# A change to a kernel

A Trainium2 kernel in raw Bass. Each change is traced through the code before it is run; then its result is given, and at the end why.

## The inputs

From the reference program:

~~~python
D_MODEL = 1024
BATCH = 1
SEQ = 256
DEPTH = 2
CHUNK = 64
N_MIXERS = 4
Q_BLOCK = 128
EPS = 1e-6
GMLP_CHUNK = 128
GMLP_WIDTH = 1024
GMLP_GROUPS = 8
GMLP_GROUP_DIM = GMLP_WIDTH // GMLP_GROUPS
DIFF_HEADS = 8
DIFF_HEAD_DIM = 64
DIFF_V_DIM = 2 * DIFF_HEAD_DIM
FOX_HEADS = 16
FOX_HEAD_DIM = 64
RNN_WIDTH = 1280
RNN_BLOCKS = 16
RNN_BLOCK_DIM = RNN_WIDTH // RNN_BLOCKS
RNN_CONV = 4
RGLRU_C = 8.0
D_FF = 2816
FFN_CONV = 3
REL_BUCKETS = 32
REL_MAX_DIST = 128
N_A = (DEPTH - 0 + N_MIXERS - 1) // N_MIXERS
N_B = (DEPTH - 1 + N_MIXERS - 1) // N_MIXERS
N_C = (DEPTH - 2 + N_MIXERS - 1) // N_MIXERS
N_D = (DEPTH - 3 + N_MIXERS - 1) // N_MIXERS
DEPTH_2 = 1
D_MIX = D_MODEL
MLA_HEADS = 8
MLA_NOPE = 64
MLA_ROPE = 32
MLA_V = 64
MLA_Q_RANK = 384
MLA_KV_RANK = 256
ROPE_BASE = 10000.0
MOBA_HEADS = 8
MOBA_HEAD_DIM = 64
MOBA_BLOCK = 256
MOBA_TOPK = 3
FFN_RES = 0.5
NEG_INF = -1e30
D_IN = sum(IN_SPLITS)
D_CAT = MLA_HEADS * MLA_V + MOBA_HEADS * MOBA_HEAD_DIM
def setup_inputs(seed=0):
    out = dict(first_inputs(seed))
    for name, value in second_inputs(seed + 1).items():
        if name != "x":
            out[name + "_2"] = value
    return out
def setup_inputs(seed=0):
    import zlib
    import numpy as np
    out = dict(_drawn_inputs(seed))
    spreads = {}
    factors = {'ffn_conv_b': 4.255,
     'ffn1_norm_2': 8.0,
     'mix_norm_2': 8.0,
     'mla_q_norm_2': 8.0,
     'mla_kv_norm_2': 8.0,
     'ffn2_norm_2': 23.134,
     'final_norm_2': 7.412}
    for name, (base, spread) in spreads.items():
        noise = np.random.default_rng([zlib.crc32(name.encode()), seed]).standard_normal(out[name].shape)
        drawn = base * np.exp(spread * noise) if base else spread * noise
        out[name] = __import__('jax').numpy.asarray(drawn.astype(out[name].dtype))
    for name, factor in factors.items():
        out[name] = (out[name] * factor).astype(out[name].dtype)
    return out
~~~

## The kernel

This version passes the check below. Parts that the changes do not touch are left out, as marked.

~~~python
import math
from contextlib import ExitStack
import concourse.bass as bass
from concourse import mybir
F32 = mybir.dt.float32
F32R = mybir.dt.float32r
I32 = mybir.dt.int32
ALU = mybir.AluOpType
ACT = mybir.ActivationFunctionType
AX_X = mybir.AxisListType.X
P = 128
T = 256
TT = T // P
D = 1024
KT = D // P
FF = 2816
NF = FF // P
W = 1024
RAWS = 5
RING = 8
EPS = 1e-6
NEG = -1.0e30
HEADS = 8
# ... lines 24 to 61 left out
def build_program(nc, io):
    with ExitStack() as ctx:
        def sb(name, shape, dt=F32):
            return ctx.enter_context(nc.sbuf_tensor(name, shape, dt))
        def ps(name, shape):
            return ctx.enter_context(nc.psum_tensor(name, shape, F32))
        def sem(name):
            return ctx.enter_context(nc.semaphore(name))
# ... lines 70 to 76 stand in the diff
        c4h = sb("c4_high", [P, T], F32R)
        c4l = sb("c4_low", [P, T], F32R)
# ... lines 79 to 85 stand in the diff
        otk = sb("otk", [P, 2, TT, P])
        dist = sb("dist", [P, SC])
# ... lines 88 to 92 left out
        ones = sb("ones", [P, P])
        diag = big2[:, 0:TT * P].rearrange("p (t q) -> p t q", t=TT)
        rtc = sb("rtc", [P, 4])
        stdc = sb("stdc", [P, 4])
        eps = sb("eps", [P, 1])
# ... lines 98 to 104 stand in the diff
        lnsd = sb("lnsd", [P, TT])
        lnr = sb("lnr", [P, TT])
# ... lines 107 to 115 left out
        Y = ps("Y", [P, 4, 512])
        G = ps("G", [P, 4, 512])
        Z, PB = G[:, 2, :], G[:, 3, :]
# ... lines 119 to 130 stand in the diff
        wsT = big3[:, 0:D]
# ... lines 132 to 141 stand in the diff
        CR, rkv = facq[:], rkvs[:]
        csum = big2[:, 0:2 * T].rearrange("p (a t) -> p a t", a=2)
        cdiags = big2[:, 2 * T:4 * T].rearrange("p (i c) -> p i c", i=4)
        relw = otk[:].rearrange("p a b c -> p (a b c)")[0:32, 0:HEADS + REL]
        lamp = otk[:, 1, :, 0:DIFF_D]
# ... lines 147 to 149 left out
        def tok(t):
            return slice(t * P, (t + 1) * P)
        def half(c):
            return slice(c * 512, (c + 1) * 512)
# ... lines 154 to 160 left out
        ld = [sem(f"landed{s}") for s in range(RAWS)]
        hi = sem("high_split")
        lo = sem("low_split")
        used = sem("panels_used")
        x_in = [sem(f"x_in{t}") for t in range(TT)]
        xt_in = [sem(f"xT_in{q}") for q in range(4)]
        g0_in, gn_in, gp_in = sem("gain_first_in"), sem("gain_pre_in"), sem("gain_post_in")
        par_in, cst_in, ws_in, rel_in, pos_in, lam_in, out_sem = (
            sem(n) for n in ("par_in", "cst_in", "ws_in", "rel_in", "pos_in", "lam_in", "out_stored"))
        consts = sem("consts_set")
        x0h, x0l, rs0_r, d0_r, r0_ps, r0_r = (
            sem(n) for n in ("x0_high", "x0_low", "rs0_r", "diag0_r", "spread0", "spread0_r"))
        rs7_r = sem("rs7_r")
        fx_ps, fx_r, fx_T = sem("first_two_ps"), sem("first_two_r"), sem("first_two_turned")
        ws_masked, rowsum_r, off_r = sem("ws_masked"), sem("rowsum_r"), sem("off_r")
        relt_ps, relt_r, rel_wr, rel_rd, bias_r = (
            sem(n) for n in ("relt_ps", "relt_r", "rel_written", "rel_read", "bias_r"))
        pos_r, ang_r, sin_r, tab_r, dist_r = (sem(n) for n in ("pos_r", "ang_r", "sin_r", "tables_r", "dist_r"))
# ... lines 179 to 186 stand in the diff
        v_ps, vg_r, mv_s, lnsd_r, vhat_r, u_sc, u_r, m_r, vp_r, s_r = (
            sem(n) for n in ("v_first", "vg_r", "mean_var", "lnsd_r", "vhat_r", "u_scaled", "u_r", "mixed_r", "vp_r", "s_r"))
        ah, al = sem("a_high_r"), sem("a_low_r")
        v_r, qk_r, sc_r, nm_r, ex_r, at_r, T_r, pt_r, pv_r, ov_r, ss_r, ot_r = (
            sem(n) for n in ("v_r", "qk_r", "scores_r", "negmax_r", "exp_r", "attn_r", "turned", "turned_r",
                             "pv_r", "ov_r", "ss_r", "out_turned"))
        ssd_r, on_r = sem("ssd_r"), sem("on_r")
        cu_r, csq_r, csum_r, cms, cstd, cdiag, cbc, ch_r, cl_r, kr_ps, kr_r = (
            sem(n) for n in ("cu_r", "csq_r", "csum_r", "cms", "cstd", "cdiag", "cbc", "ch_r", "cl_r", "kr_ps", "kr_r"))
        kt_rot, cb_r, qu_ps, qt_r, mk_r, mlav_r = (sem(n) for n in ("kt_rot", "cb_r", "qu_ps", "qt_r", "mk_r", "mlav_r"))
        ku_ps = sem("ku_ps")
        dv, pc, ac = sem("vector_chain"), sem("pool_chain"), sem("scalar_chain")
# ... lines 199 to 210 left out
        def seen_turns(a, m):
            return a if a < HEADS else HEADS + 2 * (a - HEADS) + m
        def gate_up(f):
            return G[:, 2 * (f % 2):2 * (f % 2) + 2, :]
        def head_turned(e):
            return (Y if e < 3 else G)[:, e % 2, 0:T]
        def score_banks(a):
            if a in (7, 13, 14, 15):
                return G[:, 0:2, :]
            return Y[:, 2:4, :] if a < 7 or a in (9, 11) else Y[:, 0:2, :]
        def turned_two(f, m):
            return Y[:, 1 + f, m * T:(m + 1) * T]
        def y_there(b, t, c):
            if t == 1 and c == 1:
                return used, STARTS[b]
            return y_done, 3 * (b - 1) + 2 * t + c + 1
        def sixth(b, t, i):
            return 6 * (b - 1) + 3 * t + i + 1
# ... lines 229 to 233 left out
        def _(sp):
            panels = io["panels"]
            def load(n):
                if n >= RAWS:
                    sp.wait_ge(lo, n - RAWS + 1)
                sp.dma_start(raw[:, n % RAWS, :], panels[n]).then_inc(ld[n % RAWS], 16)
            def gains(b):
                if b > 1:
                    sp.wait_ge(xn_r, 6 * (b - 1))
                sp.dma_start(gN[:], io["gains"][G_PRE + b:G_PRE + b + 1, :].to_broadcast([P, D])).then_inc(gn_in, 16)
                if b in POST:
                    if b > 1:
                        sp.wait_ge(h_r, 4 * (b - 1))
                    sp.dma_start(gP[:], io["gains"][G_POST + b - 1:G_POST + b, :].to_broadcast([P, D]))\
                        .then_inc(gp_in, 16)
            def x_part(q):
                sp.dma_start(xT[:, 2 * q:2 * q + 2, :], io["xT"][:, 2 * q:2 * q + 2, :]).then_inc(xt_in[q], 16)
# ... lines 251 to 254 left out
            x_part(2), x_part(3)
            load(4)
# ... lines 257 to 263 stand in the diff
            sp.dma_start(par[:], io["params"]).then_inc(par_in, 16)
            load(8)
            sp.dma_start(bsrow, io["b_s"].to_broadcast([P, D])).then_inc(ws_in, 16)
            load(9)
            sp.dma_start(posi[:, 0:T], io["pos_row"].to_broadcast([P, T])).then_inc(pos_in, 16)
            sp.dma_start(posi[:, T:T + TT], io["pos_col"]).then_inc(pos_in, 16)
            def table_rows(a):
                src = bass.AP(scratch, P - 1 - 16 * a, [[REL - 1, 16], [16 * REL, HEADS], [1, T]])
                sp.dma_start(bias[16 * a:16 * a + 16, :, P:SC], src).then_inc(rel_rd, 16)
            for n in range(10, PANELS):
# ... lines 274 to 276 left out
                if n == FFN0 + 2:
                    sp.wait_ge(vp_r, 2)
                    sp.wait_ge(rel_wr, 16)
                    sp.dma_start(lamrow.rearrange("p a b -> p (a b)"),
                                 io["lam"].to_broadcast([P, 4 * DIFF_D])).then_inc(lam_in, 16)
                if FFN0 + 18 <= n < FFN0 + 50 and (n - FFN0 - 18) % 4 == 0:
                    table_rows((n - FFN0 - 18) // 4)
                if n == MIX + 24:
                    sp.wait_ge(kr_r, 1)
# ... lines 286 to 288 left out
            for t in range(TT):
                for c in range(2):
                    sp.wait_ge((out0_r, out1_r)[c], t + 1)
                    sp.dma_start(io["out"][tok(t), half(c)], xn[:, t, half(c)]).then_inc(out_sem, 16)
            sp.wait_ge(out_sem, 64)
        @block.gpsimd
        def _(pool):
# ... lines 296 to 301 stand in the diff
            pool.dma_start(scratch_ap.rearrange("e (r c) -> e r c", c=REL),
                           relt[:].unsqueeze(1).to_broadcast([HEADS, 16, REL])).then_inc(rel_wr, 16)
            pool.wait_ge(ws_in, 32)
            g.memset(wsT.rearrange("p (g t) -> p g t", g=KT)[64:128, :, 0:64], 0.0).then_inc(ws_masked, 1)
# ... lines 306 to 308 left out
            ang, turn, tmp = posf[:, 0, 0:T], rot[:], krt[:]
# ... lines 310 to 314 left out
            for bits in (6, 15, 24, None):
                part = rest if bits is None else math.floor(rest * 2.0 ** bits) / 2.0 ** bits
# ... lines 317 to 328 left out
            g.tensor_tensor(dist[:], dist[:], cst[:, K_MASK:K_MASK + SC], ALU.subtract).then_inc(dist_r, 1)
# ... lines 330 to 337 left out
            g.tensor_copy(bias[:, :, 0:P], bias[:, :, SC - P:SC]).then_inc(bias_r, 1)
        @block.scalar
        def _(act):
            s = nc.scalar
            made = [0]
            def upto(last):
                for n in range(made[0], min(last, PANELS - 1) + 1):
                    if n >= RING:
                        act.wait_ge(used, n - RING + 1)
                    act.wait_ge(ld[n % RAWS], 16 * (n // RAWS) + 16)
                    s.copy(WH[:, n % RING, :], raw[:, n % RAWS, :]).then_inc(hi, 1)
                    made[0] = n + 1
# ... lines 350 to 353 left out
            def y_square(b, t, c):
                act.wait_ge(*y_there(b, t, c))
                s.activation(sqj[:, t, half(c)], Y[:, 2 * t + c, :], ACT.Square,
                             accum_out=ss1[:, t, c:c + 1]).then_inc(y_sq, 1)
            def y_root(b, t):
                act.wait_ge(y_sq, quarter(b, t, 1))
                act.wait_ge(yb_r, eighth(b, t))
# ... lines 361 to 377 stand in the diff
            def boundary(b, func):
                base = STARTS[b]
                if b in POST:
# ... lines 381 to 386 left out
                    y_square(b, 1, 0), y_square(b, 1, 1)
# ... lines 388 to 395 stand in the diff
                h_rms(b, 1)
# ... lines 397 to 399 left out
            def final_norm():
                for t in range(TT):
                    h_rms(7, t)
                    act.wait_ge(hg_r, t + 1)
                    act.wait_ge(rs7_r, t + 1)
                    s.activation(xn[:, t, half(0)], xn[:, t, half(0)], ACT.Copy, scale=rs2[:, t:t + 1])\
                        .then_inc(out0_r, 1)
            def first_two(ph, base):
                for t in range(TT):
# ... lines 409 to 412 left out
                    s.copy(first2[:, t, :], G[:, t, :]).then_inc(fx_r, 1)
                    upto(base + 7 + t)
            def share(f, base, left):
                seen = base + (FFN_AT["u", f] if f >= 2 else 2 + f)
                todo = min(seen + RING, PANELS - 1) + 1 - made[0]
                upto(made[0] - 1 + -(-todo // left))
            def lows_out(ph, base, f):
                act.wait_ge(used, base + FFN_AT["u", f] + 1)
                s.copy(lows[:, f % 2, :, :], gate_up(f)[:, :, T:2 * T]).then_inc(lw_r, 1)
            def hidden_high(ph, f):
                act.wait_ge(pr, ph * NF + f + 1)
                s.copy(AH[:, f % KT, :], wc[:, f % 2, 1, 0:T]).then_inc(hh, 1)
# ... lines 425 to 433 left out
            def conv_ffn(ph, base):
                def last_tap(f):
# ... lines 436 to 442 left out
                    for m in range(2):
                        c = c0 + 4 * m
                        last = s.activation(wb[:, f % 2, m, 0:T], src[m], ACT.Identity,
                                            bias=par[:, c + 3:c + 4], scale=par[:, c + 2:c + 3])
# ... lines 447 to 483 left out
            def exps(a):
# ... lines 485 to 488 left out
                for m in range(2):
                    s.activation(wb[:, b, m, 0:P], wa[:, b, m, 0:P], ACT.Exp, bias=nm[:, b, m:m + 1],
                                 accum_out=sm[:, b, m:m + 1])
                    last = s.activation(wb[:, b, m, P:SC], wa[:, b, m, P:SC], ACT.Exp, bias=nm[:, b, 2 + m:3 + m],
                                        accum_out=sm[:, b, 2 + m:3 + m])
# ... lines 494 to 576 left out
            def squares_out(e):
                act.wait_ge(ov_r, e + 1)
                for t in range(TT):
                    last = s.activation(rot[:, t * P:(t + 1) * P], otok[:, t, e, :], ACT.Square,
                                        accum_out=ss[:, t, e:e + 1])
# ... lines 582 to 641 left out
            for t in range(TT):
                s.copy(mobaV[:, t, :], G[:, t, :]).then_inc(v_r, 1)
            upto(B + 9)
            for k, (first, last_) in enumerate(((0, 2), (2, 4), (4, 5))):
                act.wait_ge(cu_r, k + 1)
                s.activation(csq[:, first:last_, :], craw[:, first:last_, :], ACT.Square).then_inc(csq_r, 1)
                if k < 2:
                    upto(B + 11 + 2 * k)
            for k in range(5):
                col = (C_QN + k) if k < 3 else (C_KVN + k - 3)
                s.activation(CH[k], craw[:, k, :], ACT.Copy, scale=par[:, col:col + 1]).then_inc(ch_r, 1)
# ... lines 653 to 655 left out
            s.activation(stdc[:, 0:2], Z[:, 4:6], ACT.Sqrt, bias=eps[:], scale=1.0 / Q_RANK)
            s.activation(stdc[:, 2:4], Z[:, 6:8], ACT.Sqrt, bias=eps[:], scale=1.0 / KV_RANK).then_inc(cstd, 1)
# ... lines 658 to 664 stand in the diff
            turned_out(8, 0), turned_out(8, 1)
            upto(B + 19)
# ... lines 667 to 685 left out
            for t in range(TT):
                s.activation(mlaV[:, t, :], G[:, 1 - t, :], ACT.Copy, scale=rtc[:, 2 + t:3 + t]).then_inc(mlav_r, 1)
# ... lines 688 to 705 left out
        def _(dve):
# ... lines 707 to 709 left out
            def upto(last):
                for n in range(made[0], min(last, PANELS - 1) + 1):
                    dve.wait_ge(hi, n + 1)
                    v.tensor_tensor(WL[:, n % RING, :], raw[:, n % RAWS, :], WH[:, n % RING, :].bitcast(F32),
                                    ALU.subtract).then_inc(lo, 1)
                    made[0] = n + 1
            def y_gained(b, t, c):
# ... lines 717 to 719 left out
                v.tensor_tensor(xn[:, t, half(c)], Y[:, 2 * t + c, :], gP[:, half(c)], ALU.mult).then_inc(yg_r, 1)
            def y_half_mean(b, t):
                v.tensor_scalar(bt1[:, t:t + 1], ss1[:, t, 0:1], 1.0 / D, EPS, ALU.mult, ALU.add).then_inc(yb_r, 1)
            def h_add(b, t):
                dve.wait_ge(y_std, eighth(b, t))
                link(v.reciprocal(rs1[:, t:t + 1], sd1[:, t:t + 1]))
                dve.wait_ge(yg_r, quarter(b, t, 1))
                for c in range(2):
                    v.scalar_tensor_tensor(out=h[:, t, half(c)], in0=xn[:, t, half(c)], scalar=rs1[:, t:t + 1],
                                           in1=h[:, t, half(c)], op0=ALU.mult, op1=ALU.add).then_inc(h_r, 1)
            def h_plus_y(b, t):
                for c in range(2):
# ... lines 732 to 740 stand in the diff
                if t == 0:
                    dve.wait_ge(gn_in, 16 * b)
                for k0, n in PARTS:
                    cols = slice(k0 * P, (k0 + n) * P)
                    v.scalar_tensor_tensor(out=xn[:, t, cols], in0=h[:, t, cols], scalar=rs2[:, t:t + 1],
                                           in1=gN[:, cols], op0=ALU.mult, op1=ALU.mult).then_inc(xn_r, 1)
            def x_low(b, t, i):
                dve.wait_ge(xh_r, sixth(b, t, i))
                v.tensor_tensor(x_rows(1, t, i), turned(t, i), x_rows(0, t, i).bitcast(F32), ALU.subtract)\
                    .then_inc(xl_r, 1)
            def boundary(b):
                base = STARTS[b]
                if b in POST:
                    y_gained(b, 0, 0)
# ... lines 755 to 780 stand in the diff
            def final_norm():
                dve.wait_ge(gn_in, 16 * 7)
                for t in range(TT):
# ... lines 784 to 790 stand in the diff
                    v.scalar_tensor_tensor(out=xn[:, t, half(1)], in0=h[:, t, half(1)], scalar=rs2[:, t:t + 1],
                                           in1=gN[:, half(1)], op0=ALU.mult, op1=ALU.mult).then_inc(out1_r, 1)
            def spread(ap, n):
                return ap.unsqueeze(1).to_broadcast([ap.shape[0], n, ap.shape[1]])
            def share(f, base, left):
                seen = base + (FFN_AT["u", f] if f >= 2 else 2 + f)
                todo = min(seen + RING - 1, PANELS - 1) + 1 - made[0]
                upto(made[0] - 1 + -(-todo // left))
# ... lines 799 to 806 left out
            def hidden_low(ph, f):
                dve.wait_ge(hh, ph * NF + f + 1)
                v.tensor_tensor(AL[:, f % KT, :], wc[:, f % 2, 1, 0:T], AH[:, f % KT, :].bitcast(F32), ALU.subtract)\
                    .then_inc(hl, 1)
            def ffn(ph, base, with_conv):
                upto(base + 8)
                if with_conv:
                    conv_ffn(ph, base)
                else:
# ... lines 816 to 822 stand in the diff
                        for m in range(2):
                            c = c0 + 4 * m + k
                            last = v.scalar_tensor_tensor(
                                out=wb[:, f % 2, m, T - n:T], in0=gate_of(f, m)[:, 0:n], scalar=par[:, c:c + 1],
# ... lines 827 to 832 stand in the diff
                    v.tensor_tensor(wc[:, f % 2, 1, 0:T], wc[:, f % 2, 0, 0:T], wb[:, f % 2, 1, 0:T], ALU.mult)\
                        .then_inc(pr, 1)
                for f in range(NF):
# ... lines 836 to 840 left out
                    if f == NF - 1:
# ... lines 842 to 852 stand in the diff
            def swiglu_ffn(ph, base):
                for f in range(NF):
                    if f >= 2:
                        summed(ph, f)
                        share(f, base, 3)
# ... lines 858 to 896 left out
            def x0_low(q):
                for k in (2 * q, 2 * q + 1):
                    dve.wait_ge(x0h, k + 1)
# ... lines 900 to 908 left out
            x0_low(3)
# ... lines 910 to 927 stand in the diff
            v.tensor_copy(posf[:, 0, :], posi)
            v.tensor_copy(posf[:, 1:3, :], posb).then_inc(pos_r, 1)
            upto(10)
            for t in range(TT):
# ... lines 932 to 936 left out
                if t == 0:
                    dve.wait_ge(r0_ps, 1)
                    v.tensor_copy(rkvs[:], Y[:, 1, 0:T]).then_inc(r0_r, 1)
# ... lines 940 to 958 left out
            def scale_u(k):
                dve.wait_ge(used, KT + 2 * k + 2)
# ... lines 961 to 1092 left out
            v.tensor_tensor(csum[:, 0, :], csum[:, 0, :], csq[:, 2, :], ALU.add).then_inc(csum_r, 1)
            for k in range(5):
                dve.wait_ge(ch_r, k + 1)
                col = (C_QN + k) if k < 3 else (C_KVN + k - 3)
                v.scalar_tensor_tensor(out=CL[k], in0=craw[:, k, :], scalar=par[:, col:col + 1],
                                       in1=CH[k].bitcast(F32), op0=ALU.mult, op1=ALU.subtract).then_inc(cl_r, 1)
# ... lines 1099 to 1110 left out
            v.tensor_tensor(krt[ROT:P, :], krt[ROT:P, :], rot[ROT:P, :], ALU.add).then_inc(kr_r, 1)
            dve.wait_ge(cbc, 1)
            v.tensor_tensor(CR, facq[:], PB[:, 0:T], ALU.mult)
            v.tensor_copy(rkv[0:64, :], PB[0:64, T:2 * T]).then_inc(cb_r, 1)
# ... lines 1115 to 1118 left out
            def outs(a):
                dve.wait_ge(pv_r, a + 1)
                dve.wait_ge(at_r, a + 1)
                for m in range(2):
                    for t in range(TT):
                        last = v.tensor_scalar(otk[:, a % 2, t, 64 * m:64 * m + 64],
                                               Z[:, T + t * P + 64 * m:T + t * P + 64 * m + 64],
                                               rs[:, a % 2, 2 * t + m:2 * t + m + 1], None, ALU.mult)
                last.then_inc(ov_r, 1)
# ... lines 1128 to 1134 stand in the diff
                                spread(CR, 2), ALU.mult).then_inc(qt_r, 1)
            def keys(u):
# ... lines 1137 to 1171 left out
            for a in range(12, 16):
# ... lines 1173 to 1178 left out
                outs(a)
                if a < 15:
# ... lines 1181 to 1187 stand in the diff
        @block.tensor
        def _(pe):
            mm = nc.tensor.matmul
            def ready(n):
                pe.wait_ge(lo, n + 1)
# ... lines 1193 to 1201 left out
            def wide_tile(n, out):
                pe.wait_ge(hi, n + 1)
# ... lines 1204 to 1211 left out
            def first_values():
                pe.wait_ge(hi, 1)
# ... lines 1214 to 1223 left out
            def values(b, n, q, out, t):
                ready(n)
                j = n % RING
                for k2 in range(2):
                    k = 2 * q + k2
                    part = sixth(b, t, min(k // 2, 2))
                    if b:
                        pe.wait_ge(xh_r, part)
                    else:
                        pe.wait_ge(x0h, k + 1)
                    hic, loc = WH[:, j, half(k2)], WL[:, j, half(k2)]
                    xh, xl = X2[:, k, 0, tok(t)], X2[:, k, 1, tok(t)]
                    mm(out, xh, hic, start=k == 0, stop=False)
                    mm(out, xh, loc, start=False, stop=False)
                    if b:
                        pe.wait_ge(xl_r, part)
                    else:
# ... lines 1241 to 1246 stand in the diff
                xh, xl = AH[:, slot, tok(t)], AL[:, slot, tok(t)]
                three = ((xh, WH, first, False), (xl, WH, False, False), (xh, WL, False, last))
                if last:
                    for c in range(2):
                        for x, w, start, stop in three:
                            end = mm(Y[:, 2 * t + c, :], x, w[:, j, half(c)], start=start, stop=stop)
                        end.then_inc(used if t == 1 and c == 1 else y_done, 1)
                    return
                for x, w, start, stop in three:
                    for c in range(2):
                        end = mm(Y[:, 2 * t + c, :], x, w[:, j, half(c)], start=start, stop=stop)
                if t == 1:
                    end.then_inc(used, 1)
            def turn_x(b, t, i):
                pe.wait_ge(xn_r, sixth(b, t, i))
# ... lines 1262 to 1264 left out
                last.then_inc(xt_r, 1)
            def tail(b, slots, early, hooks=None, first_at=None):
# ... lines 1267 to 1270 left out
                def part(i, t):
# ... lines 1272 to 1282 left out
                part(last, 1)
                if b < 7:
                    if not early:
                        turn_x(b, 0, 0), turn_x(b, 0, 1)
# ... lines 1287 to 1294 stand in the diff
                    turn_x(b, 1, i)
                for p in range(4):
                    last = values(b, n + p, p, out[1], 1)
# ... lines 1298 to 1309 left out
            def ffn(ph, base, b):
# ... lines 1311 to 1334 left out
                tail(b + 1, [f % KT for f in last], b < 6,
                     {(i, 0): (lambda f=f: hidden_seen(f)) for i, f in enumerate(last)})
            def scores(a):
                b = a % 2
                if a < 12:
                    pe.wait_ge(qk_r, a + 1)
                if 0 < a < 7:
                    pe.wait_ge(nm_r, a)
                for m in range(2):
                    out = score_banks(a)[:, m, :]
                    if a < 12:
                        q, k = qk[64 * m:64 * m + 64, b, 0, :], qk[64 * m:64 * m + 64, b, 1, :]
                    else:
                        q, k = qT[:, 2 * (a - 12) + m, :], kT[:, 2 * (a - 12) + m, :]
                    mm(out[:, 0:P], q[:, 0:P], k[:, 0:P], start=True, stop=True)
                    last = mm(out[:, P:SC], q[:, P:T], k[:, :], start=True, stop=True)
                last.then_inc(sc_r, 1)
            def turn(a, m):
                if a < HEADS:
                    pe.wait_ge(at_r, a + 1)
                else:
# ... lines 1356 to 1363 stand in the diff
                last.then_inc(T_r, 1)
            def weigh_values(a, m):
                pe.wait_ge(pt_r, seen_turns(a, m) + 1)
                if a and m == 0:
                    pe.wait_ge(ov_r, a)
                if a < HEADS:
                    at, vals, c0, w = wc[:, a % 2, 1, :], vg[:, :, a * P:(a + 1) * P], 0, P
                else:
                    V, e = (mobaV, 2 * (a - 8) + m) if a < 12 else (mlaV, 2 * (a - 12) + m)
                    at, vals, c0, w = wc[:, a % 2, m, :], V[:, :, e * 64:(e + 1) * 64], 64 * m, 64
                mm(Z[:, T + c0:T + c0 + w], at[:, 0:P], vals[:, 0, :], start=True, stop=True)
                mm(Z[:, T + P + c0:T + P + c0 + w], at[:, P:2 * P], vals[:, 0, :], start=True, stop=False)
                last = mm(Z[:, T + P + c0:T + P + c0 + w], at[:, 2 * P:3 * P], vals[:, 1, :], start=False, stop=True)
# ... lines 1377 to 1382 stand in the diff
                .then_inc(relt_ps, 1)
# ... lines 1384 to 1386 left out
            for t in range(TT):
                last = mm(Y[:, 1, t * P:(t + 1) * P], ones[:], diag[:, t, :], start=True, stop=True)
# ... lines 1389 to 1408 left out
            def gated(k):
                pe.wait_ge(al, k + 1)
# ... lines 1411 to 1487 left out
            def column_sums():
                pe.wait_ge(csum_r, 1)
                for q in range(2):
                    for t in range(TT):
                        c = 4 + 2 * q + t
                        last = mm(Z[:, c:c + 1], csum[:, q, tok(t)], ones[:, 0:1], start=True, stop=True)
                last.then_inc(cms, 1)
                pe.wait_ge(cu_r, 3)
                mm(Y[:, 3, 0:T], cst[:, K_PERM:K_PERM + P], krt[:], start=True, stop=True).then_inc(kr_ps, 1)
            def column_factors():
                pe.wait_ge(cdiag, 1)
# ... lines 1499 to 1513 stand in the diff
                if u < 2:
# ... lines 1515 to 1543 left out
            def mla_v():
# ... lines 1545 to 1547 left out
                for t in range(TT):
                    pe.wait_ge(mk_r, 3 + t)
                    for k in range(2):
                        xh, xl = CH[3 + k][:, tok(t)], CL[3 + k][:, tok(t)]
                        hic, loc = WH[:, j, half(k)], WL[:, j, half(k)]
                        mm(G[:, 1 - t, :], xh, hic, start=k == 0, stop=False)
                        mm(G[:, 1 - t, :], xh, loc, start=False, stop=False)
                        last = mm(G[:, 1 - t, :], xl, hic, start=False, stop=k == 1)
# ... lines 1556 to 1567 stand in the diff
            def out_rows(k):
                out_split(k)
                for t in range(TT):
                    rows(B + 24 + k, (k + 4) % KT, t, k == 0, False)
# ... lines 1572 to 1580 stand in the diff
            mla_q(3), mla_k(0), pair_out(11), mla_k(1)
            pe.wait_ge(mk_r, 1)
            pe.wait_ge(kt_rot, 16)
            scores(12)
            mla_k(2), mla_k(3), mla_v()
            pe.wait_ge(nm_r, 13)
            out_rows(0)
            pe.wait_ge(mlav_r, 2)
            for a in range(12, 15):
                turn(a, 0)
                pe.wait_ge(nm_r, a + 1)
                scores(a + 1)
                turn(a, 1)
                weigh_values(a, 0)
                if a > 12:
                    pair_out(a - 1)
                if a < 14:
                    out_rows(a - 11)
                weigh_values(a, 1)
            out_rows(3)
            turn(15, 0)
            def last_pair():
                turn(15, 1)
                weigh_values(15, 0)
                pair_out(14)
                weigh_values(15, 1)
            tail(6, [(k + 4) % KT for k in range(4, 8)], True,
                 {(0, 0): lambda: out_split(4),
# ... lines 1609 to 1664 left out
def kernel(**inputs):
# ... lines 1666 to 1708 left out
    io = {k[3:]: nc.dram_tensor(k, v.shape, mybir.dt.from_np(v.dtype), kind="ExternalInput").ap()
          for k, v in arrays.items()}
    io["out"] = nc.dram_tensor("out_y", (T, D), F32, kind="ExternalOutput").ap()
# ... lines 1712 to 1715 left out
~~~

## The check

Each version is built for the chip and then run in the instruction-level simulator with its race detector on. The run must end, and the outputs must be finite and agree with the reference within bounds. A version can fail by a data race, a semaphore race, a deadlock, NaN or inf, wrong values, a read of memory that it has not written, or a refusal by the build. The simulator fills memory that was never written with NaN and refuses most reads of bytes that still belong to an earlier tile.

## Change 1, to the kernel above

~~~diff
--- before.py
+++ after.py
@@ -70,7 +70,7 @@
         raw = sb("raw", [P, RAWS, W])
         WH = sb("w_high", [P, RING, W], F32R)
         WL = sb("w_low", [P, RING, W], F32R)
-        h = sb("h", [P, TT, D])
+        h = sb("h", [P, TT, D + 2])
         X2 = sb("x_parts", [P, KT, 2, T], F32R)
         AH = sb("a_high", [P, KT, T], F32R)
         AL = sb("a_low", [P, KT, T], F32R)
@@ -79,7 +79,7 @@
         gP = sb("gain_post", [P, D])
         gN = sb("gain_pre", [P, D])
         big1 = sb("big1", [P, 2048])
-        big2 = sb("big2", [P, 2048])
+        big2 = sb("big2", [P, 2052])
         big3 = sb("big3", [P, HEADS * SC])
         w3 = sb("w3", [P, 3, 2 * 2 * SC])
         qk = sb("qk", [P, 2, 2, T])
@@ -98,7 +98,7 @@
         junk = sb("junk", [P, 40])
         ss1, ss2 = sb("ss1", [P, TT, 2]), sb("ss2", [P, TT, 2])
         bt1, sd1, rs1 = (sb(n, [P, TT]) for n in ("bt1", "sd1", "rs1"))
-        bt, sd2, rs2 = (sb(n, [P, TT]) for n in ("bt", "sd2", "rs2"))
+        sd2, rs2 = (sb(n, [P, TT]) for n in ("sd2", "rs2"))
         g0 = sb("g0", [P, KT])
         lnst = sb("lnst", [P, TT, 2, 6])
         lnmv = sb("lnmv", [P, TT, 2])
@@ -119,12 +119,13 @@
         ident = cst[:, K_ID:K_ID + P]
         wa, wb, wc = (w3[:, i, :].rearrange("p (a b c) -> p a b c", a=2, b=2) for i in range(3))
         xn = w3[:, 1:3, :].rearrange("p a b -> p (a b)")[:, 0:TT * D].rearrange("p (t d) -> p t d", t=TT)
+        sqx = w3[:, 1:3, :].rearrange("p a b -> p (a b)")[:, 0:TT * (D + 2)].rearrange("p (t d) -> p t d", t=TT)
         posf = w3[:, 0, 0:3 * (T + TT)].rearrange("p (a b) -> p a b", a=3)
         posb = w3[:, 0, 3 * (T + TT):5 * (T + TT)].rearrange("p (a b) -> p a b", a=2).bitcast(I32)
         vg = big1[:].rearrange("p (t c) -> p t c", t=TT)
         sg = big1[:].rearrange("p (k t) -> p k t", k=KT)
-        u8 = big2[:].rearrange("p (k t) -> p k t", k=KT)
-        xT = big2[:].rearrange("p (k t) -> p k t", k=KT)
+        u8 = big2[:, 0:2048].rearrange("p (k t) -> p k t", k=KT)
+        xT = big2[:, 0:2048].rearrange("p (k t) -> p k t", k=KT)
         sqj = big2[:].rearrange("p (t d) -> p t d", t=TT)
         lows = big2[:, 0:4 * T].rearrange("p (f m t) -> p f m t", f=2, m=2)
         first2 = big1[:, 0:2 * 512].rearrange("p (t c) -> p t c", t=TT)
@@ -132,10 +133,10 @@
         off = big3[:, D:2 * D].rearrange("p (g t) -> p g t", g=KT)
         bsrow = big3[:, 2 * D:3 * D]
         bias = big3[:].rearrange("p (e c) -> p e c", e=HEADS)
-        otok = big2[:].rearrange("p (t e d) -> p t e d", t=TT, e=HEADS)
+        otok = big2[:, 0:2048].rearrange("p (t e d) -> p t e d", t=TT, e=HEADS)
         mobaV = big1[:, 0:1024].rearrange("p (t c) -> p t c", t=TT)
         mlaV = big1[:, 1024:2048].rearrange("p (t c) -> p t c", t=TT)
-        qT = big2[:].rearrange("p (e t) -> p e t", e=HEADS)
+        qT = big2[:, 0:2048].rearrange("p (e t) -> p e t", e=HEADS)
         kT = big3[:, 0:2048].rearrange("p (e t) -> p e t", e=HEADS)
         craw = w3[:, 0, 0:5 * T].rearrange("p (k t) -> p k t", k=5)
         csq = w3[:, 1, 0:5 * T].rearrange("p (k t) -> p k t", k=5)
@@ -179,8 +180,8 @@
         lam_s, lam_e = sem("lam_sums"), sem("lam_exp")
         y_done, y_sq, yg_r, yb_r, y_std, h_r = (
             sem(n) for n in ("y_done", "y_squares", "y_gained", "yb_r", "y_std", "h_r"))
-        h_sq0, h_sq1, bt_r, h_std, xn_r, xt_r, xh_r, xl_r, hg_r, out0_r, out1_r = (
-            sem(n) for n in ("h_squares0", "h_squares1", "bt_r", "h_std", "xn_r", "x_turned", "xh_r", "xl_r", "h_gained",
+        h_sq, h_std, xn_r, xt_r, xh_r, xl_r, hg_r, out0_r, out1_r = (
+            sem(n) for n in ("h_squares", "h_std", "xn_r", "x_turned", "xh_r", "xl_r", "h_gained",
                           "out0_r", "out1_r"))
         lw_r, sum_r, tap2, taps, ac_r, pr, hh, hl = (
             sem(n) for n in ("lows_r", "summed", "tap2", "taps_r", "gated", "product", "hid_high", "hid_low"))
@@ -257,7 +258,7 @@
             sp.dma_start(relw, io["rel"]).then_inc(rel_in, 16)
             load(5), load(6)
             for t in range(TT):
-                sp.dma_start(h[:, t, :], io["x"][t]).then_inc(x_in[t], 16)
+                sp.dma_start(h[:, t, 0:D], io["x"][t]).then_inc(x_in[t], 16)
             sp.dma_start(cst[:], io["consts"]).then_inc(cst_in, 16)
             load(7)
             sp.dma_start(wsT, io["w_s"]).then_inc(ws_in, 16)
@@ -296,6 +297,7 @@
             link = linker(pool, pc)
             g = nc.gpsimd
             g.memset(ones[:], 1.0)
+            g.memset(h[:, :, D:D + 1], (EPS * D) ** 0.5)
             g.memset(eps[:], EPS).then_inc(consts, 1)
             pool.wait_ge(consts, 1)
             pool.wait_ge(relt_r, 1)
@@ -361,17 +363,16 @@
                 s.activation(sd1[:, t:t + 1], ss1[:, t, 1:2], ACT.Sqrt, bias=bt1[:, t:t + 1], scale=1.0 / D)\
                     .then_inc(y_std, 1)
             def h_rms(b, t):
-                for c, done in ((0, h_sq0), (1, h_sq1)):
+                for c in range(2):
                     if b:
                         act.wait_ge(h_r, quarter(b, t, c))
                     elif c == 0:
                         act.wait_ge(x_in[t], 16)
-                    s.activation(sqj[:, t, half(c)] if b else xn[:, t, half(c)], h[:, t, half(c)], ACT.Square,
-                                 accum_out=ss2[:, t, c:c + 1]).then_inc(done, 1)
-                act.wait_ge(h_sq1, 2 * b + t + 1)
-                act.wait_ge(bt_r, 2 * b + t + 1)
-                s.activation(sd2[:, t:t + 1], ss2[:, t, 1:2], ACT.Sqrt, bias=bt[:, t:t + 1], scale=1.0 / D)\
-                    .then_inc(h_std, 1)
+                    cols = slice(c * 512, (c + 1) * 512 + c)
+                    s.activation((sqj if b else sqx)[:, t, cols], h[:, t, cols], ACT.Square, scale=D ** -0.5,
+                                 accum_out=ss2[:, t, c:c + 1]).then_inc(h_sq, 1)
+                act.wait_ge(h_sq, 4 * b + 2 * t + 2)
+                s.activation(sd2[:, t:t + 1], ss2[:, t, 1:2], ACT.Sqrt, bias=ss2[:, t, 0:1]).then_inc(h_std, 1)
             def x_high(b, t, i):
                 act.wait_ge(xt_r, sixth(b, t, i))
                 s.copy(x_rows(0, t, i), turned(t, i)).then_inc(xh_r, 1)
@@ -388,8 +389,8 @@
                     y_root(b, 1)
                     x_high(b, 0, 2)
                 else:
+                    upto(base + 2)
                     h_rms(b, 0)
-                    upto(base + 2)
                     x_high(b, 0, 0), x_high(b, 0, 1)
                     upto(base + 3)
                     x_high(b, 0, 2)
@@ -658,7 +659,7 @@
             preload(ACT.Exp)
             def cast(a):
                 act.wait_ge(ot_r, a + 1)
-                s.copy(AH[:, a - 4 if a < 12 else a - 12, :], PB[:, 0:T]).then_inc(ah, 1)
+                s.copy(AH[:, a - 4 if a < 12 else a - 12, :], Z[:, 0:T]).then_inc(ah, 1)
             exps(8)
             upto(B + 17)
             qk_out(9)
@@ -732,9 +733,6 @@
                     dve.wait_ge(*y_there(b, t, c))
                     v.scalar_tensor_tensor(out=h[:, t, half(c)], in0=Y[:, 2 * t + c, :], scalar=RESIDUAL[b],
                                            in1=h[:, t, half(c)], op0=ALU.mult, op1=ALU.add).then_inc(h_r, 1)
-            def half_mean(b, t):
-                dve.wait_ge(h_sq0, 2 * b + t + 1)
-                v.tensor_scalar(bt[:, t:t + 1], ss2[:, t, 0:1], 1.0 / D, EPS, ALU.mult, ALU.add).then_inc(bt_r, 1)
             def x_normed(b, t):
                 dve.wait_ge(h_std, 2 * b + t + 1)
                 link(v.reciprocal(rs2[:, t:t + 1], sd2[:, t:t + 1]))
@@ -755,26 +753,21 @@
                     y_half_mean(b, 0)
                     y_gained(b, 0, 1)
                     h_add(b, 0)
-                    half_mean(b, 0)
                     upto(base + (3 if b == 1 else 2))
                     x_normed(b, 0)
                     x_low(b, 0, 0), x_low(b, 0, 1)
                     y_gained(b, 1, 0)
                     y_half_mean(b, 1)
                     y_gained(b, 1, 1)
+                    h_add(b, 1)
                     x_low(b, 0, 2)
-                    h_add(b, 1)
-                    half_mean(b, 1)
-                    upto(base + 3)
                 else:
                     h_plus_y(b, 0)
-                    half_mean(b, 0)
+                    upto(base + 2)
                     x_normed(b, 0)
-                    upto(base + 2)
                     x_low(b, 0, 0), x_low(b, 0, 1), x_low(b, 0, 2)
-                    upto(base + 3)
                     h_plus_y(b, 1)
-                    half_mean(b, 1)
+                upto(base + 3)
                 x_normed(b, 1)
                 for i in range(3):
                     x_low(b, 1, i)
@@ -784,7 +777,6 @@
                     h_plus_y(7, t)
                     dve.wait_ge(h_r, quarter(7, t, 1))
                     v.tensor_tensor(xn[:, t, half(0)], h[:, t, half(0)], gN[:, half(0)], ALU.mult).then_inc(hg_r, 1)
-                    half_mean(7, t)
                     dve.wait_ge(h_std, 14 + t + 1)
                     v.reciprocal(rs2[:, t:t + 1], sd2[:, t:t + 1]).then_inc(rs7_r, 1)
                     dve.wait_ge(rs7_r, t + 1)
@@ -816,7 +808,7 @@
                     swiglu_ffn(ph, base)
                 upto(base + 3 * NF + 1)
             def conv_ffn(ph, base):
-                def first_taps(f):
+                def first_taps(f, between=None):
                     dve.wait_ge(tap2, ph * NF + f + 1)
                     c0 = C_CONV + (ph * NF + f) * 8
                     for k, n in ((1, T - 1), (0, T - 2)):
@@ -827,6 +819,8 @@
                                 in1=wb[:, f % 2, m, T - n:T], op0=ALU.mult, op1=ALU.add)
                         if k:
                             link(last)
+                            if between is not None:
+                                between()
                     last.then_inc(taps, 1)
                 def gated_up(f):
                     dve.wait_ge(ac_r, ph * NF + f + 1)
@@ -842,11 +836,13 @@
                         upto(base + 3 * NF - 1)
                     elif f >= 2:
                         share(f, base, 3)
+                    if f == NF - 1:
+                        first_taps(f, lambda: hidden_low(ph, NF - 2))
+                        continue
                     first_taps(f)
                     if f:
                         hidden_low(ph, f - 1)
-                    if f < NF - 1:
-                        share(f, base, 1)
+                    share(f, base, 1)
                 dve.wait_ge(taps, ph * NF + NF)
                 gated_up(NF - 1)
                 hidden_low(ph, NF - 1)
@@ -910,18 +906,13 @@
             upto(5)
             dve.wait_ge(relt_ps, 1)
             v.tensor_copy(relt, Y[0:HEADS, 3, 0:REL]).then_inc(relt_r, 1)
-            upto(7)
-            half_mean(0, 0)
             upto(8)
-            half_mean(0, 1)
             dve.wait_ge(h_std, 2)
             link(v.reciprocal(rs2[:], sd2[:]))
             dve.wait_ge(cst_in, 16)
             for t in range(TT):
                 last = v.tensor_scalar(diag[:, t, :], ident, rs2[:, t:t + 1], None, ALU.mult)
             last.then_inc(rs0_r, 1)
-            upto(7)
-            upto(8)
             dve.wait_ge(pos_in, 32)
             v.tensor_scalar(posb[:, 0, :], posi, 12, None, ALU.arith_shift_right)
             link(v.tensor_scalar(posb[:, 1, :], posi, 4095, None, ALU.bitwise_and))
@@ -1128,7 +1119,7 @@
             def low_out(a):
                 dve.wait_ge(ah, HEADS + a + 1)
                 k = a - 4 if a < 12 else a - 12
-                v.tensor_tensor(AL[:, k, :], PB[:, 0:T], AH[:, k, :].bitcast(F32), ALU.subtract).then_inc(al, 1)
+                v.tensor_tensor(AL[:, k, :], Z[:, 0:T], AH[:, k, :].bitcast(F32), ALU.subtract).then_inc(al, 1)
             def queries(u):
                 dve.wait_ge(*Q_DONE[u])
                 v.tensor_tensor(qT[:, 2 * u:2 * u + 2, :], G[:, (7 + u) % 2, :].rearrange("p (m t) -> p m t", m=2),
@@ -1181,7 +1172,6 @@
                     weigh(a + 1)
             low_out(15)
             upto(B + 34)
-            upto(B + 35)
             boundary(6)
             ffn(3, FFN3, False)
             final_norm()
@@ -1241,6 +1231,23 @@
                         pe.wait_ge(x0l, k + 1)
                     last = mm(out, xl, hic, start=False, stop=k == KT - 1)
                 return last
+            def last_values(b, n, out, t):
+                part = sixth(b, t, 2)
+                ready(n)
+                pe.wait_ge(xh_r, part)
+                def both(level, W_part, q, last=False):
+                    for k2 in range(2):
+                        k = 2 * q + k2
+                        end = mm(out, X2[:, k, level, tok(t)], W_part[:, (n + q - 2) % RING, half(k2)],
+                                 start=False, stop=last and k2 == 1)
+                    return end
+                both(0, WH, 2), both(0, WL, 2)
+                pe.wait_ge(hi, n + 2)
+                both(0, WH, 3)
+                pe.wait_ge(xl_r, part)
+                both(1, WH, 2), both(1, WH, 3)
+                ready(n + 1)
+                return both(0, WL, 3, True)
             def rows(n, slot, t, first, last):
                 ready(n)
                 j = n % RING
@@ -1287,8 +1294,9 @@
                     turn_x(b, 0, 2)
             def first_four(b, out, done=None):
                 n = STARTS[b]
-                for p in range(4):
-                    last = values(b, n + p, p, out[0], 0)
+                for p in range(2):
+                    values(b, n + p, p, out[0], 0)
+                last = last_values(b, n + 2, out[0], 0)
                 if done is not None:
                     last.then_inc(done, 1)
                 for i in range(3):
@@ -1356,8 +1364,6 @@
                     pe.wait_ge(ex_r, a + 1)
                 if seen_turns(a, m):
                     pe.wait_ge(pt_r, seen_turns(a, m))
-                if a >= 10 and m == 0:
-                    pe.wait_ge(al, HEADS + (12 if a == 12 else a - 1))
                 src = wc[:, a % 2, 0, :] if a < HEADS else wb[:, a % 2, m, :]
                 for c in range(3):
                     last = nc.tensor.transpose(PB[:, c * P:(c + 1) * P], src[:, c * P:(c + 1) * P], ident)
@@ -1377,6 +1383,12 @@
                 if a < HEADS or m == 1:
                     last.then_inc(pv_r, 1)
             pe.wait_ge(consts, 1)
+            def run_up(n):
+                for _ in range(n):
+                    mm(Y[:, 0, 0:P], ones[:], ones[:], start=True, stop=True)
+            run_up(12)
+            pe.wait_ge(x0h, 1)
+            run_up(4)
             value_panels(0, 0, (0, 1))
             pe.wait_ge(rel_in, 16)
             mm(Y[0:HEADS, 3, 0:REL], relw[:, 0:HEADS], relw[:, HEADS:HEADS + REL], start=True, stop=True)\
@@ -1499,15 +1511,15 @@
                 for t in range(4):
                     last = mm(PB[:, t * P:(t + 1) * P], ones[:], cdiags[:, t, :], start=True, stop=True)
                 last.then_inc(cbc, 1)
-            def moba_pair(j):
+            def moba_pair(j, between=None):
                 if j < 2:
                     pe.wait_ge(v_r, 6 - j)
                 else:
                     pe.wait_ge(qk_r, HEADS + j - 1)
                 for m in range(2):
                     tile_out(B + 10 + 2 * j + m, G[:, (j + 1) % 2, m * T:(m + 1) * T])
-                    if j == 1 and m == 0:
-                        column_factors()
+                    if m == 0 and between is not None:
+                        between()
             def mla_q(u):
                 if u == 0:
                     pe.wait_ge(cl_r, 5)
@@ -1556,12 +1568,9 @@
                 last.then_inc(used, 1)
             def pair_out(a):
                 pe.wait_ge(ov_r, a + 1)
-                if a in (11, 15):
-                    pe.wait_ge(al, HEADS + a)
-                else:
-                    pe.wait_ge(pt_r, seen_turns(a + 1, 1) + 1)
+                pe.wait_ge(al, HEADS + a)
                 for t in range(TT):
-                    last = nc.tensor.transpose(PB[:, t * P:(t + 1) * P], otk[:, a % 2, t, :], ident)
+                    last = nc.tensor.transpose(Z[:, t * P:(t + 1) * P], otk[:, a % 2, t, :], ident)
                 last.then_inc(ot_r, 1)
             def out_split(k):
                 pe.wait_ge(al, 2 * HEADS + k + 1)
@@ -1572,9 +1581,11 @@
             moba_pair(0)
             column_sums()
             scores(8)
-            moba_pair(1)
+            moba_pair(1, column_factors)
             pe.wait_ge(cb_r, 1)
-            turn(8, 0), scores(9), turn(8, 1), weigh_values(8, 0), moba_pair(2), weigh_values(8, 1)
+            turn(8, 0)
+            moba_pair(2, lambda: (scores(9), turn(8, 1), weigh_values(8, 0)))
+            weigh_values(8, 1)
             turn(9, 0), scores(10), turn(9, 1), weigh_values(9, 0), pair_out(8), moba_pair(3), weigh_values(9, 1)
             turn(10, 0), scores(11), turn(10, 1), weigh_values(10, 0), pair_out(9), mla_q(0), weigh_values(10, 1)
             turn(11, 0), mla_q(1), turn(11, 1), weigh_values(11, 0), pair_out(10), mla_q(2), weigh_values(11, 1)
~~~

### Trace

1. The hunks, in diff order.
- `h` gains two columns per row and `big2` gains four. `bt` is dropped.
- `sqx` is a new view of `w3[:, 1:3]`. `u8`, `xT`, `otk`, `qT` are cut to `big2[:, 0:2048]`, and `sqj` rows become 1026 wide.
- Semaphores `h_sq0`, `h_sq1`, `bt_r` become `h_sq`. The load of x writes `h[:, t, 0:D]`.
- Pool memsets `h[:, :, D:D+1]`. ACT `h_rms` is rewritten, and one `upto` moves ahead of it.
- `cast` and `low_out` read `Z[:, 0:T]` instead of `PB[:, 0:T]`. `pair_out` writes Z.
- DVE: `half_mean` goes; boundary order changes; `first_taps` gains `between`; some `upto` calls go.
- PE: new `last_values` and `run_up`; `moba_pair` takes a hook; the `al` wait leaves `turn`; `pair_out` always waits on `al`.

2. Norm arithmetic. The scale is `D ** -0.5` = 1/32. For c=0 `cols` is 0:512, for c=1 it is 512:1025, 513 elements. The extra element is sqrt(1e-6·1024), and its scaled square is 1e-6 = EPS. So `ss2[...,0] + ss2[...,1]` is the mean square plus EPS, and Sqrt with a pointer bias gives the old result. ScalarE takes [P,1] bias operands. This closes on `bias=ss2[:, t, 0:1]`.

3. `h_sq` counts. Each (b,t) adds two. At (0,0) the wait is 2, at (0,1) it is 4, at (3,1) 16, at (7,1) 32, each equal to the running total. Only ACT increments and waits on it. `h_std` keeps one increment per (b,t), so DVE's `2 * b + t + 1` still fits.

4. Bounds. `sqj` row 1 is 1026..2051, and the write ends at 2050 of 2052. `sqx` needs 2052 of the two `w3` rows, each 4·SC wide. SC covers P+T = 384 columns, since `k[:, :]` fills T columns from P, so there are 3072. Both fit.

5. Who writes the pad column before `h_rms(0, t)` reads it? Pool's memset precedes `g.memset(eps[:], EPS).then_inc(consts, 1)`. Each Q7 core handles its own partitions in order, so a waiter on `consts` is safe. The printed `h_rms` waits only on `x_in[t]`; whether ACT met `consts` earlier lies in left-out lines. This stays open, without a finding. The DMA to `0:D` and the memset are disjoint.

6. Does moving ACT's `upto(base + 2)` first form a cycle? Panel base+2 needs `used` ≥ base−5, and its load needs `lo` ≥ base−2. DVE has already gone to the FFN's `base + 3 * NF + 1`, past that. The tail's length in an FFN is left out. With the four-slot tail of the attention phase, `used` reaches base−4 before the tail. No cycle appears.

7. DVE's boundary. With POST, `h_add(b, 1)` now precedes `x_low(b, 0, 2)`. It waits on `y_std`, from ACT's `y_root(b, 1)`, which stands before `x_high(b, 0, 2)`; `yb_r` and `yg_r` come from earlier DVE lines. Without POST, `h_plus_y(b, 1)` precedes `upto(base + 3)` and waits for PE's tail, which needs no panel base+3. PE asks for that panel's low only at `ready(n + 1)` in `last_values`, after the tail. This closes.

8. `last_values(b, n + 2, ...)`. Inside it q=2 gives slot n%8 and q=3 gives (n+1)%8. `ready(n)` covers the first panel, `hi` ≥ n+2 covers the second's high, `ready(n + 1)` its low. The terms are high·WH and high·WL for q=2; high·WH for q=3; low·WH for both; high·WL for q=3. That is all twelve matmuls. k=4..7 all lie in part 2, so `sixth(b, t, 2)` covers them, and `stop` falls on the last. The group opened at k=0 in `values`.

9. `first_taps` at NF−1. `hidden_low(ph, NF - 2)` sits between k=1 and k=0, so `taps` for NF−1 now follows a wait on `hh`. Would ACT delay `hidden_high(NF-2)` until `taps`(NF−1)? The ACT loop is left out, so nothing is concluded. DVE's start drops only repeated or `half_mean` work; `upto(8)` precedes the `h_std` wait as before.

10. `run_up`. `ones` is complete after `consts`. Sixteen closed groups write `Y[:, 0, 0:P]`, and no other engine is shown reading that bank then. The pause for `x0h` waits on a semaphore that ACT raises. This closes on `start=True, stop=True`.

11. `moba_pair(2, ...)` puts panel B+14 ahead of `scores(9)`. Its bank G[:,1] held pair 0, and the wait `qk_r` ≥ HEADS+1 = 9 covers head 8's copy. Whether DVE makes B+14's low before work on head 9 is left out.

12. `pair_out` moves to Z, which is `G[:, 2, :]`, one bank of 512 fp32. Columns 0:256 hold the turned pair; `weigh_values` writes columns 256:512 of the same bank. The bytes are disjoint and the bank and quadrants shared. The Trainium skill's PSUM page says a TensorE write and a ScalarE or VectorE read in one bank and quadrant collide even at disjoint columns, and must be guarded by bank and quadrant. Formerly PB, bank 3, was rewritten only behind an `al` wait. What guards Z now?

13. PE before the pair is written: `pair_out(14)` waits `ov_r` ≥ 15, so `outs(14)` has read Z, and `al` ≥ 22, so `low_out(13)` is finished. Earlier readers are ordered.

14. PE after it, in `last_pair`: `turn(15, 1)`, `weigh_values(15, 0)`, `pair_out(14)`, `weigh_values(15, 1)`. The final call waits only on `pt_r` ≥ `seen_turns(15, 1) + 1` = 24; its `ov_r` wait applies only to m=0. That `pt_r` reports the copy of `turn(15, 1)`, which PE issued before `pair_out(14)`. Meanwhile `ot_r` releases ACT's `s.copy(AH..., Z[:, 0:T])`, then DVE's `low_out(14)` reads `Z[:, 0:T]`. No printed wait puts `al` for pair 14 before the matmuls into `Z[:, T + c0...]`.

15. Could `pt_r` carry the order indirectly? Copies out of PB are `turned_out`, which appears on ACT. If ACT ran `cast(14)` before `turned_out(15, 1)`, `cast` would be ordered, but `low_out(14)` runs on DVE after `ah` and posts only `al`, which PE does not await there. The same holds for `weigh_values(9, 1)` after `pair_out(8)`: `moba_pair(3)` waits `qk_r` and panel counts, with no direct `al`. At a=13, `out_rows(2)` waits `al` ≥ 19, pair 10, while pair 12 needs 21.

16. Accumulation bits. The transposes clear the bank's bits, but the groups of `weigh_values(a, 0)` are closed and the data stay. Values in Z are not lost that way.

17. Ranking. The main finding is the unguarded bank 2: TensorE writes of `weigh_values(a, 1)` beside ACT and DVE reads of the pair. It is possible on every pair interleaved that way, and most direct at heads 14 and 15, where no PE work separates them. The unseen `consts` wait and the conv loop's ACT order are lesser doubts. The forecast is a PSUM bank conflict, reported as a data race; it would fall only if left-out lines order those reads.

Verdict before the run: it fails with a data race (chance of passing: 42 in 100).

### Result

The version failed with a data race.

~~~text
PsumBankConflict: PSUM bank conflict (core 0): PE WRITE(G) and the earlier Activation READ(G) both use PSUM bank 6, partitions 0-31, and nothing orders them: the earlier instruction is Activation instruction #815 and engine PE is only synchronized with Activation instructions through #814.
Prior Instruction I-2666 : ACT TensorCopy wait:S[out_turned]>=9 out=[dt.float32r@a_high_set+1024:[[2048, 128], [1, 256]]] in=[dt.float32@G_set+1024:[[2048, 128], [1, 256]]]  update:S[a_high_r]++1
Current Instruction I-11015 :  PE Matmult wait:S[turned_r]>=12 out=[dt.float32@G_set+1344:[[2048, 128], [1, 64]]] in=[dt.float32@big1_set+192:[[2048, 128], [1, 64]], dt.float32@w3_set+4224:[[4608, 128], [1, 128]]] start_tensor_calc=True stop_tensor_calc=True tile_size=(128, 128) tile_position=(0, 0) 
~~~

## Trying a fix

Steps 12 to 15 found this: `turned_r`>=12 marks `weigh_values(9, 1)`; ACT #815 is `cast(8)`, beyond #814. The repair tried here awaits the pair's `al`, covering DVE too, before bank 6 is rewritten, also in `weigh_values(12, 0)` after `pair_out(11)`. One wait in `weigh_values` serves all.

~~~diff
--- before.py
+++ after.py
@@ -1373,4 +1373,6 @@
                 if a and m == 0:
                     pe.wait_ge(ov_r, a)
+                if a > 8 and (m == 1 or a == 12):
+                    pe.wait_ge(al, HEADS + a)
                 if a < HEADS:
                     at, vals, c0, w = wc[:, a % 2, 1, :], vg[:, :, a * P:(a + 1) * P], 0, P
~~~

Pair a−1 raises `al` to HEADS + a only after `cast` and `low_out` have read Z, so PE's next write to that bank is ordered after both reads. The new risk is a deadlock if DVE ran `outs(a)` before `low_out(a - 1)`. For head 15 the printed loop end rules that order out; for heads 9 to 11 the lines are left out. A later hidden fault is also possible, but passing is likelier. Chance of passing: 77 in 100.

The patched version passed the check.

The run confirms, in the simulator and not on a chip, that PE waiting on `al` before `weigh_values` cures the reported fault and that no deadlock follows. The DVE order for heads 9 to 11 was a guess at left-out lines; so were the DVE order for heads 13 and 14 and ACT's place for each `cast`. No run tested the `a == 12` clause alone; at m=1 it only repeats a wait. Z stays the pair's bank; given up is the overlap of those matmuls with both reads.

## Why change 1 failed

The rule is in the message and in the Trainium skill's PSUM page: a TensorE write and a ScalarE or VectorE read of one bank and quadrant must be ordered, even at disjoint columns. Before the change the pair went to PB, in another bank, and `turn(10, 0)` waited `al` >= 17, the count of `low_out(8)`. On a chip the two collide whenever they overlap in time.

The trace in hindsight. The forecast was right. Step 12 decided it, by asking what guards Z, and step 15 named the reported place with "no direct `al`". Step 14 followed heads 14 and 15, which the message does not name; the patch orders them too, so whether they alone would have failed is not shown.

Step 1 has a wrong name: the view cut to `big2[:, 0:2048]` is `otok`, while `otk` is a tensor of its own that the change leaves alone. Nothing later rests on it. The banks 2 and 3 of steps 12 and 17 are counted inside `G`; the message counts `Z` as bank 6.

Steps 5, 6, 9, 10 and 11 rested partly on left-out lines; in step 10 the lines that raise `x0h` are not printed. The patched version leaves the pad column, the boundary order, `last_values`, the conv change, `run_up` and the `moba_pair` hook as the change made them, and it passed, so those doubts close for the simulator. The conclusion of step 16 needs only that the groups are closed.

To carry over. When a PSUM result moves into another bank, check that each access to it is ordered against every access that a different engine makes to the same bank and 32-partition quadrant, reads against reads included, whatever the columns.
